# A change to a kernel

A Trainium2 kernel in raw Bass. Each change is traced through the code before it is run; then its result is given, and at the end why.

## The inputs

From the reference program:

~~~python
D_MODEL = 1024
BATCH = 1
SEQ = 512
DEPTH = 2
CHUNK = 64
Q_BLOCK = 128
RMS_EPS = 1e-6
ROPE_THETA = 500000.0
MLA_ROPE_THETA = 10000.0
MACARON_WEIGHT = 0.5
N_MOD = 9
D_FF = 2816
FOX_HEADS = 8
FOX_HD = 64
FOX_GATE_BIAS = 3.0
DSA_HEADS = 8
DSA_HD = 64
DSA_ROT = DSA_HD // 4
IDX_HEADS = 4
IDX_HD = 64
IDX_ROT = IDX_HD // 4
DSA_TOPK_MAX = 256
MLA_HEADS = 8
MLA_NOPE = 128
MLA_ROPE = 64
MLA_V = 128
MLA_Q_LORA = 384
MLA_KV_LORA = 256
MLA_DOWN = MLA_Q_LORA + MLA_KV_LORA + MLA_ROPE
HYB_SIZES = (FOX_HEADS * FOX_HD, FOX_HEADS * FOX_HD, FOX_HEADS * FOX_HD, FOX_HEADS,
             DSA_HEADS * DSA_HD, DSA_HEADS * DSA_HD, DSA_HEADS * DSA_HD,
             IDX_HEADS * IDX_HD, IDX_HEADS, IDX_HD)
HYB_IN = sum(HYB_SIZES)
HYB_OUT = FOX_HEADS * FOX_HD + DSA_HEADS * DSA_HD
N_EVEN = (DEPTH + 1) // 2
N_ODD = DEPTH // 2
D_FF_2 = 4 * D_MODEL
EPS = 1e-6
NEG_BIG = -1e30
M_HEADS = 4
M_DIM = D_MODEL // 16
M_WIDTH = M_HEADS * M_DIM
M_CONV = 4
M_CHUNK = 128
def setup_inputs(seed=0):
    out = dict(first_inputs(seed))
    for name, value in second_inputs(seed + 1).items():
        if name != "x":
            out[name + "_2"] = value
    return out
def setup_inputs(seed=0):
    import zlib
    import numpy as np
    out = dict(_drawn_inputs(seed))
    spreads = {}
    factors = {'norm_g': 5.083,
     'fox_b_f': 3.504,
     'mla_q_norm': 8.0,
     'mla_kv_norm': 8.0,
     'mlstm_norm_g_2': 8.0,
     'diff_q_norm_g_2': 7.515,
     'diff_k_norm_g_2': 7.57,
     'diff_subln_g_2': 4.37,
     'hgrn_lb_param_2': 3.283,
     'hgrn_norm_g_2': 8.0}
    for name, (base, spread) in spreads.items():
        noise = np.random.default_rng([zlib.crc32(name.encode()), seed]).standard_normal(out[name].shape)
        drawn = base * np.exp(spread * noise) if base else spread * noise
        out[name] = __import__('jax').numpy.asarray(drawn.astype(out[name].dtype))
    for name, factor in factors.items():
        out[name] = (out[name] * factor).astype(out[name].dtype)
    return out
~~~

## The kernel

This version passes the check below. Parts that the changes do not touch are left out, as marked.

~~~python
import math
from contextlib import ExitStack
import numpy as np
import concourse.bass as bass
from concourse import mybir
F32 = mybir.dt.float32
F32R = mybir.dt.float32r
I32 = mybir.dt.int32
U32 = mybir.dt.uint32
ALU = mybir.AluOpType
ACT = mybir.ActivationFunctionType
AX = mybir.AxisListType
P = 128
T = 512
# ... lines 15 to 24 left out
NEG = -1e30
LOWEST = -3e38
RMS_EPS = 1e-6
FOX_H = 8
DSA_H = 8
# ... lines 30 to 32 left out
DUO_STEPS = (FOX_H + DSA_H) // 2 * 4
DIFF_H = 4
RING = 4
# ... lines 36 to 65 left out
        for ch, per in chains:
# ... lines 67 to 80 left out
        self.it, self.per, self.base = None, 0, 0
    def enter(self, per):
        self.base, self.per = self.n, per
# ... lines 84 to 86 left out
        self.it = None
# ... lines 88 to 102 left out
    def got(self, name, n=1):
        self.seen[name] = self.seen.get(name, 0) + n
        self.eng.wait_ge(self.sems(name), self.seen[name])
# ... lines 106 to 117 left out
    def __init__(self, high, first, late=0, gates=None):
        self.high, self.first, self.late, self.gates = high, first, late, gates
# ... lines 120 to 125 left out
FQ, FK, DQ, DK, IQ, IK, GT, FV, DV = 0, 4, 8, 12, 16, 18, 19, 20, 24
HYB_TURN = ((IQ, IQ + 1), (IK,), (DQ, DQ + 1), (DQ + 2, DQ + 3), (DK, DK + 1), (DK + 2, DK + 3))
HYB_TURNS = 11
CQ, CKV, KR, QN, QR, KN, MV = 0, 3, 5, 6, 14, 18, 26
XQ, XK, XO, AQ, AK, HQ, HF, HG, GI, GF, XV, AV, HV, SP = 0, 2, 4, 6, 10, 14, 16, 18, 20, 21, 22, 24, 28, 30
def build(nc, x, small, consts, consts2, pos, adab, w, out):
    with ExitStack() as ctx:
        sems = {}
        def s(name):
            if name not in sems:
                sems[name] = ctx.enter_context(nc.semaphore(name))
            return sems[name]
# ... lines 138 to 143 left out
        def over(name, shape, base, chunk=0):
            return nc.alloc_sbuf_tensor_at(name, shape, F32R, offset=place[base] + 4 * T * chunk)
        h = sb("h", [P, DC, T])
        u = sb("u", [P, DC, T])
        big = sb("big", [P, 32, T])
        wk = sb("wk", [P, 6, T])
        tabs = sb("tabs", [P, 4, T])
        ring = sb("ring", [P, RING, SLAB])
        S = sb("S", [P, 2, T])
        E = sb("E", [P, 4, T])
# ... lines 154 to 162 left out
        tmp = sb("tmp", [P, 2, 2 * T])
        rt = sb("rt", [P, T])
        rstd = sb("rstd", [P, T])
        sq = sb("sq", [P, 2, T])
        st = sb("st", [P, 64])
        stat = sb("stat", [P, 4, 4])
# ... lines 169 to 172 left out
        row_of = sb("row_of", [P, 8], F32R)
        u_lo = over("u_lo", [P, DC, T], "u")
        Z = nc.alloc_sbuf_tensor_at("Z", [P, 4, T], F32, offset=place["rt"])
# ... lines 176 to 182 stand in the diff
        posi = big[:, 24, :].bitcast(I32)
        sqa = wk[:, 3, :]
        tmpf = tmp[:, :, :].rearrange("p a b -> p (a b)")
# ... lines 186 to 192 left out
        XBS = ctx.enter_context(nc.psum_tensor("XB", [P, 4, T], F32))
        XB = [XBS[:, i, :] for i in range(4)]
# ... lines 195 to 228 left out
        OD = [tabs[:, 0:3, :].rearrange("p a b -> p (a b)").rearrange("p (j t) -> p j t", j=2),
              wk[:, 0:3, :].rearrange("p a b -> p (a b)").rearrange("p (j t) -> p j t", j=2)]
        def cc(name, a=0, n=None):
            t, (o, wd) = (cst, COFF[name]) if name in COFF else (cst2, COFF2[name])
            return t[:, o + a:o + (wd if n is None else a + n)]
        rt4 = st[:, 54:58]
        R = tabs[:, 3, :]
        mean4, first4 = st[:, 0:4], st[:, 8:12]
        def square_home(c, late, second=False):
            if second:
                return tabs[:, 2 + c % 2, :] if c else rt[:, :]
            return sq[:, c % 2, :] if c else rstd[:, :] if late else sqa
        def square_bank(c):
# ... lines 242 to 264 stand in the diff
            return sm[:, SOFF[name][0] + a:SOFF[name][0] + a + n]
        def blk(b):
            return slice(b * P, (b + 1) * P)
        def half(i):
            return slice(64 * (i % 2), 64 * (i % 2) + 64)
# ... lines 270 to 273 left out
        mv = [vals(MV + 2 * i, 256) for i in range(3)] + [tmpf[:, 0:1024].rearrange("p (t c) -> p t c", c=256)]
        xv, av, hv = vals(XV, 256), vals(AV, T), vals(HV, 256)
        def ffn_order(up, down, ada, more=0):
# ... lines 277 to 292 left out
        for name, n, width, _, two in ORDER:
# ... lines 294 to 321 left out
        def beside(pl, name):
# ... lines 323 to 332 left out
        SLAB_ORDER = {"hyb": HYB_ORDER, "in0": IN_ORDER, "in1": IN_ORDER}
# ... lines 334 to 345 left out
        def _(sp):
            pl = Place(sp, s)
            def load_ada(a, it):
# ... lines 349 to 353 left out
                src = w["ada"][a] if isinstance(it, int) else w["ada"][it * RING + a]
                sp.dma_start(ada_in[:, a % 2, :], src).then_inc(s(f"ada_in{a % 2}"), 16)
# ... lines 356 to 378 left out
            for name, n, width, _, _ in ORDER:
# ... lines 380 to 387 left out
                def load(k, it):
                    slab = pl.slab + k
                    if slab >= RING:
                        sp.wait_ge(s("lin_done"), at(slab - RING + 1, it, RING))
                        src = w[name][SLAB_ORDER[name][k] if name in SLAB_ORDER else k] if isinstance(it, int) \
                            else w[name][it * RING + k]
                        sp.dma_start(ring[:, slab % RING, 0:width], src).then_inc(s(f"w_in{slab % RING}"), 16)
# ... lines 395 to 408 left out
        def _(pe):
            pl = Place(pe, s)
            def mm(o, lhsT, rhs, start=True, stop=True):
                return pe.matmul(o, lhsT=lhsT, rhs=rhs, start=start, stop=stop)
# ... lines 413 to 418 left out
            def linear(name, kind, src, after=None, fresh=None, amid=None):
# ... lines 420 to 531 left out
            def mixed(name):
                ready = set()
                def src(c):
# ... lines 535 to 539 left out
            def input_of(high):
                def src(c):
# ... lines 542 to 554 left out
            def hidden_src(n, per=1):
# ... lines 556 to 558 left out
                def src(c):
# ... lines 560 to 564 left out
            def ffn(up, down):
                src, fresh = norm(u_hi1, up == "gu00")
# ... lines 567 to 570 left out
            def rotate(chunks, weights):
                for i, c in enumerate(chunks):
                    if pl.rope + i >= 2:
                        pe.wait_ge(s("rope_done"), pl.rope + i - 1)
                    mm(XB[1 + (pl.rope + i) % 2][:, :], weights, big[:, c, :]).then_inc(s("rot_done"), 1)
                pl.rope += len(chunks)
            def diff_attention(l, score, val, beside):
                n_units = DIFF_H * NB
                u0, p0, h0 = 2 * l * n_units, pl.prob, pl.head
                for n in range(n_units + 3):
                    if n < n_units:
                        hh, qb = divmod(n, NB)
                        for m in range(2):
# ... lines 584 to 586 left out
                            score(hh, m, qb, XB[k % 3]).then_inc(s("diff_scores"), 1)
# ... lines 588 to 597 left out
                    if n >= 3:
                        i = n - 3
                        hh, qb = divmod(i, NB)
                        if qb == 0 and h0 + hh >= 2:
                            pe.wait_ge(s("o_taken"), h0 + hh - 1)
# ... lines 603 to 631 left out
            src, fresh = norm(u_hi1)
            def index_products(first):
                pe.wait_ge(s("rope_done"), 3)
                pe.wait_ge(s("iw_taken"), 1)
                pe.wait_ge(s("cum_ready"), 1)
                for n in range(first, first + 2):
                    qb, i = n // IDX_H + 1, n % IDX_H
                    if n >= 2:
# ... lines 640 to 654 stand in the diff
                    pe.wait_ge(s(f"lin_taken{g % 2}"), g // 2 + 1)
                    for b in range(NB):
                        last = mm(XB[3][:, 4 * b:4 * b + 4], big[64:68, GT, blk(b)], cc("ident")[64:68, 64:68])
# ... lines 658 to 687 stand in the diff
                    if 0 <= n - 2 < n_steps:
                        k, qb = pl.duo + n - 2, (n - 2) % NB
                        if k >= 1:
                            pe.wait_ge(s("duo_pt"), k)
                        pe.wait_ge(s("duo_probs"), 2 * (k + 1))
                        for j in range(2):
                            for b in range(qb + 1):
                                last = pe.transpose(LP[1][:, j, blk(b)], E[:, 2 * (k % 2) + j, blk(b)], cc("ident"))
                        last.then_inc(s("duo_transposed"), 1)
                    if n >= 3:
                        k, (g, qb) = pl.duo + n - 3, divmod(n - 3, NB)
                        if qb == 0 and wide:
                            pe.wait_ge(s("o_taken"), pl.head + 2 * g)
                        elif qb == 0 and pl.head + g >= 2:
                            pe.wait_ge(s("o_taken"), pl.head + g - 1)
                        pe.wait_ge(s("duo_pt"), k + 1)
                        pt = sq if k % 2 else ET
                        for b in range(qb + 1):
                            for j in range(2):
                                o = LP[0][:, j, blk(qb)] if wide else LP[0][half(j), (pl.head + g) % 2, blk(qb)]
                                last = mm(o, val(2 * g + j, b), pt[:, j, blk(b)], start=b == 0, stop=b == qb)
                        last.then_inc(s("pv_duo"), 1)
                pl.duo += n_steps
# ... lines 711 to 723 stand in the diff
                return v[:, b, 64 * i:64 * i + 64]
            def banks_free(n):
                if n == 2:
                    pl.groups_taken()
            duo_attention((FOX_H + DSA_H) // 2, duo_scores, duo_values, banks_free)
            pe.wait_ge(s("o_taken"), pl.head)
            linear("hybo", "fm", mixed("hybo"))
# ... lines 731 to 733 left out
            src, fresh = norm(u_hi1)
# ... lines 735 to 778 left out
            def mla_scores(g, qb, banks):
                W = (qb + 1) * P
                for j in range(2):
                    mm(banks[j][:, 0:W], big[:, QN + 2 * g + j, blk(qb)], big[:, KN + 2 * g + j, 0:W], stop=False)
                for j in range(2):
                    mm(banks[j][:, 0:W], big[half(j), QR + g, blk(qb)], big[half(j), KR, 0:W], start=False)\
                        .then_inc(s("duo_scores"), 1)
            pe.wait_ge(s("rope_done"), pl.rope)
# ... lines 787 to 792 left out
            for l in range(DEPTH):
                src, fresh = late_norm(twice=l == 0, gates=l)
# ... lines 795 to 813 left out
                def level(step):
# ... lines 815 to 821 left out
                    for cp in range(2):
# ... lines 823 to 825 left out
                        for b in range(NB):
                            for j in range(2):
                                r, bank = half(j), XB[2 * cp + j]
# ... lines 829 to 934 left out
                def weighted(n):
# ... lines 936 to 938 left out
                    for j in range(2):
                        hh = 2 * cp + j
# ... lines 941 to 983 left out
                src = mixed(f"wo{l}")
# ... lines 985 to 1031 left out
                src, fresh = late_norm()
# ... lines 1033 to 1036 left out
        def _(act):
            pl = Place(act, s)
            def f(o, i, fn, **kw):
                return act.activation(o, i, fn, **kw)
            def high(q, it=0):
# ... lines 1042 to 1046 left out
                f(used_part(q, w_high(q, width)), used_part(q, ring[:, slot, 0:width]), ACT.Copy).then_inc(s("w_high"), 1)
            def high_quarter(q, i):
# ... lines 1049 to 1051 left out
                f(quarter(w_high(q, width), i), quarter(ring[:, slot, :], i), ACT.Copy).then_inc(s("wo_high"), 1)
            def high_mixed(name, c, n=1):
                o = mixed_high(name, c)
                if n == 1:
                    f(o, u[:, c, :], ACT.Copy).then_inc(s("mix_high"), 1)
                else:
                    f(big_r[:, AV + c:AV + c + n, :], u[:, c:c + n, :], ACT.Copy).then_inc(s("mix_high"), n)
            def layer(name, take=None, last=False, behind=None):
                n = WIDTH[name][0]
                def body(k, it):
                    if take:
                        take(k, it)
                    if k or name != "hyb":
                        high(pl.cut + k + 2, it)
                    if behind:
                        behind(k)
                slab_loop(act, n - 2, body, peel=n if name in SLAB_ORDER else None)
                for k in (n - 2, n - 1):
                    if take:
                        take(k, 0)
                    if not last:
                        high(pl.cut + k + 2)
                    if behind:
                        behind(k)
                pl.slab += n
                pl.group += n
                pl.cut += n
            def high_input(dst, shift=None):
                for c in range(DC):
                    act.wait_ge(s("u_scaled"), pl.tu + c + 1)
                    if shift is None:
                        f(dst[:, c, :], u[:, c, :], ACT.Copy).then_inc(s("u_high"), 1)
# ... lines 1084 to 1087 left out
            def late_chunk(c, gains, twice):
                f(u_hi2[:, c, :], h[:, c, :], ACT.Copy, scale=gains[:, c:c + 1]).then_inc(s("u_high"), 1)
# ... lines 1090 to 1092 left out
                if twice:
                    if c >= 3:
                        act.wait_ge(s("second_added"), c - 2)
                    f(square_home(c, True, True), h[:, c, :], ACT.Square, scale=sp_("final_g", c)).then_inc(s("seconds"), 1)
# ... lines 1097 to 1104 left out
            def late_rms(gains, per=1, cut_at=(7,), twice=False):
# ... lines 1106 to 1118 left out
                f(rt4, XB[1][:, 0:NB], ACT.Sqrt, scale=1.0 / D, bias=cc("eps")).then_inc(s("rt_ready"), 1)
                pl.norm += 1
                if twice:
                    pl.got("second_mean")
                    f(mean4, mean4, ACT.Sqrt, bias=cc("eps")).then_inc(s("second_root"), 1)
            def hrms(per=1, cut_at=(7,)):
# ... lines 1125 to 1143 left out
                f(rt4, XB[1][:, 0:NB], ACT.Sqrt, scale=1.0 / D, bias=cc("eps")).then_inc(s("rt_ready"), 1)
                pl.norm += 1
            def ffn(l, j, up, down, per=1):
# ... lines 1147 to 1151 left out
                for part in "ab":
                    g0, s0 = pl.group, pl.slab
                    def silu(k, it):
                        act.wait_ge(s("lin_done"), at(s0 + k + 1, it, RING))
                        p = (g0 + k) % 2
                        f(tmp[:, p, 0:T], LP[p][:, 0, :], ACT.Silu).then_inc(s("silu_done"), 1)
                    layer(up + part, silu)
                    pl.low += FC // 2
                    if up + part == "gu11a":
                        pl.got("second_raw")
                        f(st[:, 22:26], st[:, 18:22], ACT.Exp).then_inc(s("second_exp"), 1)
                        pl.got("second_raw")
                        f(st[:, 46:50], st[:, 42:46], ACT.Exp).then_inc(s("second_exp"), 1)
                    layer(down + part, last=part == "b",
                          behind=final_chunk if down + part == "dn11b" else angles if up + part == "gu00a" else None)
            def angles(k):
                for i in range(4) if k == DC - 1 else ():
                    pl.got("ang_ready")
                    f(tabs[:, i, :], big[:, ANGLES[i], :], ACT.Sin).then_inc(s("tab_ready"), 1)
            def diff_attention(l, beside):
                n_units = DIFF_H * NB
                u0, p0 = 2 * l * n_units, pl.prob
                for n in range(n_units + 2):
                    if n < n_units:
                        W = (n % NB + 1) * P
                        if n >= 2:
                            act.wait_ge(s("probs_done"), p0 + n - 1)
                        for m in range(2):
                            k = 2 * n + m
                            act.wait_ge(s("diff_max"), u0 + k + 1)
                            f(E[:, k % 4, 0:W], S[:, m, 0:W], ACT.Exp, scale=-1.0, bias=stat[:, k % 4, 0:1],
                              accum_out=stat[:, k % 4, 1:2]).then_inc(s("diff_exp"), 1)
                    if n >= 2:
# ... lines 1185 to 1188 left out
                        f(ET[:, i % 2, 0:W], XB[3][:, 0:W], ACT.Copy).then_inc(s("pt_done"), 1)
                    beside(n)
                pl.prob += n_units
            def duo_attention(pairs, beside=None, behind=None):
                n_steps = pairs * NB
                for n in range(n_steps + 2):
                    if n >= 2:
                        k, W = pl.duo + n - 2, ((n - 2) % NB + 1) * P
                        act.wait_ge(s("duo_transposed"), k + 1)
                        if k >= 2:
                            act.wait_ge(s("pv_duo"), k - 1)
                        pt = sq if k % 2 else ET
                        f(pt[:, :, 0:W], LP[1][:, :, 0:W], ACT.Copy).then_inc(s("duo_pt"), 1)
                    if n < n_steps:
                        k, W = pl.duo + n, (n % NB + 1) * P
# ... lines 1204 to 1210 stand in the diff
                    if behind:
                        behind(n)
                pl.duo += n_steps
# ... lines 1214 to 1222 left out
            def index_relus(first):
                for n in range(first, first + 2):
                    act.wait_ge(s("idx_done"), n + 1)
                    f(idx_bank(n), idx_bank(n), ACT.Relu, scale=0.125).then_inc(s("idx_relu"), 1)
            def hyb_take(k):
                g, c = pl.group + k, 2 * HYB_ORDER[k]
                act.wait_ge(s("lin_done"), pl.slab + k + 1)
                if c == IK:
                    o = LP[g % 2][:, 0, :]
                    f(sp_("foxb")[32:40, :], sp_("foxb")[0:8, :], ACT.Copy)
                    f(big[0:32, GT, :], o[64:96, :], ACT.Copy)
                    f(big[32:40, GT, :], o[64:72, :], ACT.Copy)
                    f(big[64:68, GT, :], o[96:100, :], ACT.Copy)
                    f(big[0:64, IK, :], o[0:64, :], ACT.Copy)
                    f(big[64:128, IK, :], o[0:64, :], ACT.Copy).then_inc(s(f"lin_taken{g % 2}"), 1)
                    return
# ... lines 1239 to 1246 stand in the diff
                if k == 2:
                    pl.got("gate_abs")
# ... lines 1249 to 1263 stand in the diff
            def behind_heads(n):
                if n % NB == 3 and n >= 7 and n < 32:
                    cut_output("hybo", n // NB - 1)
# ... lines 1267 to 1270 left out
            duo_attention((FOX_H + DSA_H) // 2, None,
                          behind_heads)
            cut_output("hybo", 7)
            layer("hybo", last=True)
# ... lines 1275 to 1287 left out
            def round_latents(k):
                act.wait_ge(s(f"lin_taken{(first + k) % 2}"), (first + k) // 2 + 1)
                for c in ((0, 1), (2, 3), (4,))[k]:
                    f(latent_high(c), big[:, c, :], ACT.Copy).then_inc(s("latent_high"), 1)
# ... lines 1292 to 1302 left out
            def beside_heads(n):
# ... lines 1304 to 1314 left out
            for l in range(DEPTH):
# ... lines 1316 to 1320 left out
                def squares_of(k, it):
# ... lines 1322 to 1330 left out
                    if k == 1:
                        f(gate_rest(0), XB[2][64:68, :], ACT.Copy)
                        f(gate_rest(1), XB[2][96:100, :], ACT.Copy).then_inc(s("gates_moved"), 1)
# ... lines 1334 to 1337 left out
                def level_exp(step):
                    pl.got("x_ready")
                    z = Z[:, 2 * (step % 2):2 * (step % 2) + 2, :]
                    f(z, z, ACT.Exp).then_inc(s("ex_ready"), 1)
# ... lines 1342 to 1346 left out
                def behind_slab(k):
                    if k == 2:
                        qk_root(0)
                    if k == 4:
                        pl.got("gate_abs")
                        f(gate_row(4), gate_row(4), ACT.Exp, scale=-1.0).then_inc(s("scalar_chain"), 1)
                        pl.got("scalar_chain")
                        f(gate_row(4), gate_row(4), ACT.Ln, bias=1.0).then_inc(s("gate_ln"), 1)
                        qk_root(1)
                    if k == 5:
                        slab_taken(k)
                        f(big[:, SP:SP + 2, :], big[:, HF:HF + 2, :], ACT.Sigmoid, scale=-1.0).then_inc(s("scalar_chain"), 1)
# ... lines 1359 to 1367 left out
                    if k == 7:
                        pl.got("em_log")
                        f(gate_row(0), gate_row(0), ACT.Exp, scale=-1.0).then_inc(s("em_rows"), 1)
# ... lines 1371 to 1389 left out
                def memory_exp(n):
# ... lines 1391 to 1394 left out
                    for j in range(2):
                        hh = 2 * cp + j
                        f(E[:, 2 * (n % 2) + j, 0:T - b * P], Z[:, hh, b * P:T], ACT.Exp,
                          bias=tokw[:, 4 * b + hh:4 * b + hh + 1]).then_inc(s("me_done"), 1)
                def beside_maps(n):
                    if n == 9:
                        pl.got("h_mix")
                        f(tabs[:, 0:2, :], u[:, 6:8, :], ACT.Square).then_inc(s("mix_squared"), 1)
                        square_head(0, wk[:, 0, :])
                    if n in (10, 12):
                        pl.got("g_ready")
                        f(Z[:, n - 10:n - 8, :], LP[1][:, :, :], ACT.Copy).then_inc(s("g_taken"), 1)
# ... lines 1407 to 1417 left out
                for n in range(2, 2 * NB):
                    memory_exp(n)
                    high_quarter(pl.cut + (n - 1) // 4, (n - 1) % 4)
                    if n == 2:
                        pl.got("mix_summed")
                        f(mix_col(0), XB[3][:, 0:32], ACT.Sqrt, scale=1.0 / P, bias=cc("eps")).then_inc(s("mix_root"), 1)
# ... lines 1424 to 1455 left out
        def _(gp):
# ... lines 1457 to 1462 left out
            def layer(name, take=None, last=False, behind=None):
                n = WIDTH[name][0]
                def body(k, it):
                    if take:
                        take(k, it)
                    if k or name != "hyb":
                        rest(pl.cut + k + 2, it)
                    if behind:
                        behind(k)
                slab_loop(gp, n - 2, body, peel=n if name in SLAB_ORDER else None)
                for k in (n - 2, n - 1):
                    if take:
                        take(k, 0)
                    if not last:
                        rest(pl.cut + k + 2)
                    if behind:
                        behind(k)
                pl.group += n
                pl.cut += n
            def low_hidden(n, per):
                g0, first = pl.group, pl.low
                pl.low += n // per
                def take(k, it):
# ... lines 1486 to 1490 left out
                    src = tmp[:, p, (2 - per) * T:2 * T].rearrange("p (a b) -> p a b", a=per)
# ... lines 1492 to 1626 left out
        def _(dve):
# ... lines 1628 to 1665 left out
            def take(name, body, before=None):
                n = WIDTH[name][0]
                n_ada = beside(pl, name)
                def one(k, it):
# ... lines 1670 to 1801 left out
            def second_block_constants():
# ... lines 1803 to 1842 left out
                dve.nop().then_inc(s("second_raw"), 1)
# ... lines 1844 to 1894 left out
            def turn(chunks, t, cosines):
                for i, c in enumerate(chunks):
                    k = pl.rope + i
                    sines = XB[1 + k % 2][:, :]
                    dve.wait_ge(s("rot_done"), k + 1 - HYB_TURNS)
                    link(tt(sines, t, sines, ALU.mult))
                    dve.wait_ge(s("rope_cos"), k + 1)
                    tt(big[:, c, :], sines, cosines[:, k % 2, :], ALU.add).then_inc(s("rope_done"), 1)
                pl.rope += len(chunks)
                dve.wait_ge(s("rope_done"), pl.rope)
            def diff_attention(l, dst, lam, beside):
# ... lines 1906 to 1910 left out
                for n in range(n_units + 3):
                    if n < n_units:
                        W = (n % NB + 1) * P
# ... lines 1914 to 1937 left out
            def duo_attention(pairs, bias, dst, beside=None, wide=False):
                n_steps = pairs * NB
                def out_of(g):
                    dve.wait_ge(s("pv_duo"), pl.duo + (g + 1) * NB)
                    for j in range(2) if wide else ():
                        dve.tensor_copy(u[:, dst + 2 * g + j, :], LP[0][:, j, :]).then_inc(s("o_taken"), 1)
                    if not wide:
                        dve.tensor_copy(u[:, dst + g, :], LP[0][:, (pl.head + g) % 2, :]).then_inc(s("o_taken"), 1)
                for n in range(n_steps + 3):
# ... lines 1947 to 1953 stand in the diff
                                dve.wait_ge(s("duo_exp"), 2 * (k - 2) + j + 1)
                            dve.tensor_tensor_reduce(
                                out=duo_masked(k)[:, j, 0:W], in0=XB[e][:, 0:W], in1=bias(2 * g + j, qb, W), scale=1.0,
                                scalar=-LOWEST, op0=ALU.add, op1=ALU.min, accum_out=stat[:, e, 0:1])\
                                .then_inc(s("duo_max"), 1)
                    if 1 <= n <= n_steps:
                        k, W = pl.duo + n - 1, ((n - 1) % NB + 1) * P
                        e = 2 * (k % 2)
                        dve.wait_ge(s("duo_exp"), 2 * (k + 1))
                        link(dve.reciprocal(stat[:, e:e + 2, 3:4], stat[:, e:e + 2, 1:2]))
                        for j in range(2):
                            ts(E[:, e + j, 0:W], E[:, e + j, 0:W], stat[:, e + j, 3:4], None, ALU.mult)\
                                .then_inc(s("duo_probs"), 1)
                    if beside:
                        beside(n)
                    if n >= 3 and (n - 2) % NB == 0:
                        out_of((n - 2) // NB - 1)
                pl.duo += n_steps
                pl.head += 2 * pairs if wide else pairs
# ... lines 1973 to 1980 left out
            tt(mod[:, 0:2 * UP0], XB[3][:, 0:2 * UP0], modb[:, 0:2 * UP0], ALU.add).then_inc(s("ada_done"), UP0)
            ffn(0, 0, "gu00", "dn00")
            dve.wait_ge(s("const_in"), 32)
            pl.got("tab_ready", 4)
            link(dve.tensor_reduce(turn_sign, cc("rot16"), AX.X, ALU.add))
            link(ts(tabs[:, 0, :], tabs[:, 0, :], turn_sign, -1.0, ALU.mult, ALU.mult))
            for r in (0, 32):
                link(dve.tensor_copy(row_of[r:r + 32, :], cc("ident", r, 8)[r:r + 32, :]))
            mod_in(0, 1)
            def gates_high():
                r40, g = slice(0, 40), pl.group + 1
                dve.wait_ge(s(f"lin_taken{g % 2}"), g // 2 + 1)
                link(ts(hyb_row(0), big[r40, GT, :], sp_("foxb")[r40, :], None, ALU.add))
                link(ts(hyb_row(1), hyb_row(0), 0.0, None, ALU.min))
                stt(hyb_row(2), hyb_row(0), -1.0, hyb_row(0), ALU.mult, ALU.max).then_inc(s("gate_abs"), 1)
            def gates_sum():
                pl.got("gate_ln")
                link(tt(gate_logs, hyb_row(1), gate_logs, ALU.subtract))
                link(dve.tensor_tensor_scan(hyb_row(1), ones_row(slice(0, 40)), gate_logs, 0.0, ALU.mult, ALU.add))
                low = slice(32, 40)
                link(ts(cum_parts[0:40, :], hyb_row(1), 1.0, None, ALU.mult))
                tt(cum_parts[low, :], sq[low, 1, :], cum_parts[low, :].bitcast(F32), ALU.subtract)\
                    .then_inc(s("cum_ready"), 1)
            def index_sums(first):
                for n in range(first, first + 2):
                    qb, i = n // IDX_H + 1, n % IDX_H
                    sc = select_tile(qb)
                    dve.wait_ge(s("idx_relu"), n + 1)
                    iwc = tokw[:, 4 * qb + i:4 * qb + i + 1]
                    before = sc if i else cc("chunk", T - (qb + 1) * P, (qb + 1) * P)
                    stt(sc, idx_bank(n), iwc, before, ALU.mult, ALU.add).then_inc(s("idx_used"), 1)
                    dve.wait_ge(s("idx_used"), n + 1)
            def select(r):
                qb, i = 1 + r // (TOPK // 8), r % (TOPK // 8)
                W, sc = (qb + 1) * P, select_tile(qb)
                work, eq = tmpf[:, 1152:1152 + W], wk[:, 5, 0:W] if qb == 3 else tmpf[:, 1664:1664 + W]
                src = work if i else sc
                link(dve.max(st[:, 0:8], src))
                if i < TOPK // 8 - 1:
                    link(dve.match_replace(work, st[:, 0:8], src, LOWEST))
                    return
                thr = st[:, 7:8]
                link(ts(work, sc, thr, 0.0, ALU.is_gt, ALU.add, accum_out=st[:, 8:9]))
                link(ts(st[:, 9:10], st[:, 8:9], -1.0, float(TOPK), ALU.mult, ALU.add))
                link(ts(eq, sc, thr, None, ALU.is_equal))
# ... lines 2026 to 2032 stand in the diff
                for c in HYB_TURN[k]:
                    r = pl.rope
                    sines = XB[1 + r % 2][:, :]
                    link(dve.stream_shuffle(sines, big[:, c, :], TURNED))
                    link(tt(sines, tabs[:, 0, :], sines, ALU.mult))
                    dve.wait_ge(s("rope_cos"), r + 1)
                    tt(big[:, c, :], sines, big[:, 22 + r % 2, :], ALU.add).then_inc(s("rope_done"), 1)
                    pl.rope += 1
                dve.wait_ge(s("rope_done"), pl.rope)
# ... lines 2042 to 2056 left out
            value_tokens = tokens([fv[:, :, 0:256], fv[:, :, 256:512], dv[:, :, 0:256], dv[:, :, 256:512]])
            def hybv_taken(k, it, p):
                value_tokens(k, it, p)
# ... lines 2060 to 2079 stand in the diff
                if n in (22, 23, 24, 26):
# ... lines 2081 to 2087 stand in the diff
            ffn(0, 2, "gu01", "dn01")
            ffn(1, 0, "gu10", "dn10")
            mod_in(1, 1)
            def latents(k, it, p):
                pl.got("latent_squared")
                for i, (c, g) in enumerate((((0, sp_("q_norm", 0)), (1, sp_("q_norm", 1))),
# ... lines 2094 to 2104 left out
            def scaled(dst0, tile):
                def body(k, it, p):
                    tt(big[:, dst0 + 2 * k:dst0 + 2 * k + 2, :], LP[p][:, :, :],
                       tile.unsqueeze(1).to_broadcast([P, 2, T]), ALU.mult).then_inc(s(f"lin_taken{p}"), 1)
# ... lines 2109 to 2125 left out
            def values_taken(k, it, p):
                tt(mv[k], LPF[p].rearrange("p (t c) -> p t c", c=256),
                   latent_root(1).unsqueeze(2).to_broadcast([P, NB, 256]), ALU.mult).then_inc(s(f"lin_taken{p}"), 1)
# ... lines 2129 to 2144 left out
            for l in range(DEPTH):
# ... lines 2146 to 2161 left out
                def gates_end():
# ... lines 2163 to 2168 left out
                    dve.nop().then_inc(s("em_log"), 1)
                    link(ts(gate_row(1), gate_row(4), -1.0, None, ALU.mult))
                    dve.nop().then_inc(s("gates_rows"), 1)
                def turn_qk(k):
                    g = pl.group - 1 + k
                    dve.wait_ge(s(f"lin_taken{g % 2}"), g // 2 + 1)
                    for i in range(2):
# ... lines 2176 to 2180 left out
                        tt(big[:, c, :], sines, Z[:, r % 2, :], ALU.add).then_inc(s("rope_done"), 1)
                    pl.rope += 2
                    dve.wait_ge(s("rope_done"), pl.rope)
# ... lines 2184 to 2216 left out
                def exponents(step):
                    b, p = 1 << (step - 1), 2 * (step % 2)
                    Bv, X = (t.rearrange("p c (j i b) -> p (c j) i b", i=2, b=b)
# ... lines 2220 to 2222 left out
                    tt(X[:, :, 1, :], Bv[:, :, 1, :], ref, ALU.subtract).then_inc(s("x_ready"), 1)
# ... lines 2224 to 2324 left out
                def memory_weights(n):
                    W = T - memory_step(n)[1] * P
# ... lines 2327 to 2409 left out
def _const_table(lam):
# ... lines 2411 to 2421 left out
    for name, half in (("rot16", 8), ("rot64", 32)):
# ... lines 2423 to 2438 left out
        same = i[:, None] // (2 * b) == i[None, :] // (2 * b)
        lv.append((same & (i[:, None] // b % 2 == 0) & (i[None, :] // b % 2 == 1)) * 1.0)
    put("levels", np.concatenate(lv, 1))
    for name, rot, theta in (("invf16", 16, 500000.0), ("invf64", 64, 10000.0)):
        half = rot // 2
# ... lines 2444 to 2449 left out
    half = 8
# ... lines 2451 to 2460 left out
        for half in range(2):
# ... lines 2462 to 2472 left out
def kernel(**inp):
# ... lines 2474 to 2477 left out
    def put(name, v, at=0, rows=P):
# ... lines 2479 to 2497 left out
    W = {"ada": np.concatenate([_fm(a["ada_w"][l]) for l in range(DEPTH)])}
# ... lines 2499 to 2549 left out
    got = r.results[0]["out"]
    return np.ascontiguousarray(got.transpose(1, 0, 2).reshape(D, T).T)[None]
~~~

## The check

Each version is built for the chip and then run in the instruction-level simulator with its race detector on. The run must end, and the outputs must be finite and agree with the reference within bounds. A version can fail by a data race, a semaphore race, a deadlock, NaN or inf, wrong values, a read of memory that it has not written, or a refusal by the build. The simulator fills memory that was never written with NaN and refuses most reads of bytes that still belong to an earlier tile.

## Change 1, to the kernel above

~~~diff
--- before.py
+++ after.py
@@ -176,7 +176,8 @@
         u_hi1 = over("u_hi1", [P, DC, T], "big", 28)
         u_hi2 = over("u_hi2", [P, DC, T], "wk")
         kv_high = over("kv_high", [P, 2, T], "wk", 4)
-        cum_parts = over("cum_parts", [P, T], "sq")
+        cum_parts = over("cum_parts", [P, T], "rstd")
+        tmp_r = over("tmp_r", [P, 4 * T], "tmp")
         w_lo = over("w_lo", [P, RING, SLAB], "ring")
         w_hi = over("w_hi", [P, 2, SLAB], "S")
         big_r = over("big_r", [P, 32, T], "big")
@@ -242,23 +243,21 @@
             return XB[2 + c % 2][:, :] if 0 < c < DC - 2 else square_home(c, False)
         def root4(b=0, n=1):
             return st[:, 58 + b:58 + b + n]
-        def cum_tile(hh):
-            return big[:, IQ + hh - 4, :] if hh >= 4 else (rt[:, :], rstd[:, :], tabs[:, 0, :], tabs[:, 1, :])[hh]
         def hyb_row(i):
-            return (sq[0:40, 0, :], sq[0:40, 1, :], rt[0:40, :])[i]
+            return (rt[0:40, :], sq[0:40, 1, :], sq[0:40, 0, :])[i]
         gate_logs = XB[0][0:40, :]
         def idx_bank(n):
             return XB[3 * (n % 2)][:, 0:(n // IDX_H + 2) * P]
-        masks = wk[:, 4, 0:2 * P]
+        chunk_mask, causal_mask, ident_r = (kv_high[:, 0, i * P:i * P + P] for i in range(3))
         def key_gain(l):
             return st[:, 12 + l:13 + l]
         turn_sign = st[:, 14:15]
         TURNED = [8, 9, 10, 11, 12, 13, 14, 15, 0, 1, 2, 3, 4, 5, 6, 7] + list(range(16, 32))
         def duo_masked(k):
             return S if k % 2 == 0 else big[:, 28:30, :] if k < DUO_STEPS else wk[:, 0:2, :]
-        def select_tile(qb):
+        def select_tile(qb, tile=tmpf):
             o = (0, 256, 640)[qb - 1]
-            return tmpf[:, o:o + (qb + 1) * P]
+            return tile[:, o:o + (qb + 1) * P]
         def ones_row(rows, n=T):
             return cc("ones", 0, 1)[rows, :].to_broadcast([rows.stop - rows.start, n])
         def sp_(name, a=0, n=1):
@@ -640,15 +639,6 @@
                         pe.wait_ge(s("idx_used"), n - 1)
                     mm(idx_bank(n), big[half(i), IQ + i // 2, blk(qb)],
                        big[half(i), IK, 0:(qb + 1) * P]).then_inc(s("idx_done"), 1)
-            def spread_gates(first, banks):
-                if first == 0:
-                    pl.got("cum_ready")
-                    pe.wait_ge(s("rope_done"), HYB_TURNS)
-                for i, bank in enumerate(banks):
-                    if first + i >= 2:
-                        pe.wait_ge(s("cum_taken"), first + i - 1)
-                    mm(bank[:, :], row_of[0:40, first + i:first + i + 1].to_broadcast([40, P]),
-                       cum_parts[0:40, :]).then_inc(s("cum_spread"), 1)
             def index_and_rope(k):
                 if k == 2:
                     g = pl.group + 1
@@ -658,30 +648,34 @@
                     last.then_inc(s("iw_raw"), 1)
                 if 3 <= k < 9:
                     index_products(2 * (k - 3))
-                if k >= 8:
-                    spread_gates(2 * k - 16, [XB[1], XB[2]])
             linear("hyb", "fm", src, after=index_and_rope, fresh=fresh)
             pl.rope += HYB_TURNS
-            linear("hybv", "tm", src, after=lambda k: spread_gates(4 + 2 * k, [XB[1], XB[2]]) if k < 2 else None)
+            linear("hybv", "tm", src)
             def fox_scores(g, qb, banks):
                 W, d = (qb + 1) * P, slice(qb * P, (qb + 1) * P)
                 for j in range(2):
                     mm(banks[j][:, 0:W], big[half(j), FQ + g, blk(qb)], big[half(j), FK + g, 0:W], stop=False)
                 for j in range(2):
-                    mm(banks[j][:, d], cc("ident"), masks[:, P:2 * P], start=False)\
-                        .then_inc(s("duo_scores"), 1)
+                    one = row_of[0:40, 2 * g + j:2 * g + j + 1].to_broadcast([40, P])
+                    mm(banks[j][:, 0:W], one, cum_parts[0:40, 0:W], start=False, stop=False)
+                for j in range(2):
+                    mm(banks[j][:, d], ident_r, causal_mask, start=False).then_inc(s("duo_scores"), 1)
             def dsa_scores(g, qb, banks):
                 W = (qb + 1) * P
                 for j in range(2):
-                    mm(banks[j][:, 0:W], big[half(j), DQ + g, blk(qb)], big[half(j), DK + g, 0:W])\
+                    mm(banks[j][:, 0:W], big[half(j), DQ + g, blk(qb)], big[half(j), DK + g, 0:W], stop=False)
+                for j in range(2):
+                    mm(banks[j][:, 0:W], ident_r, select_tile(qb, tmp_r) if qb else chunk_mask, start=False)\
                         .then_inc(s("duo_scores"), 1)
             def duo_attention(pairs, scores, val, beside=None, wide=False):
                 n_steps = pairs * NB
                 for n in range(n_steps + 3):
                     if n < n_steps:
                         k = pl.duo + n
-                        if k >= 2:
+                        if k >= 2 and wide:
                             pe.wait_ge(s("duo_max"), 2 * (k - 1))
+                        elif k >= 2:
+                            pe.wait_ge(s("duo_exp"), 2 * (k - 1))
                         scores(n // NB, n % NB, XB[2 * (k % 2):2 * (k % 2) + 2])
                         if beside:
                             beside(n)
@@ -711,13 +705,14 @@
                 pl.head += 2 * pairs if wide else pairs
             pe.wait_ge(s("rope_done"), pl.rope)
             pe.wait_ge(s("idx_used"), 3 * IDX_H)
-            pe.wait_ge(s("cum_taken"), 8)
             pl.got("masks_ready")
             FOX_G = FOX_H // 2
             def duo_scores(g, qb, banks):
                 if g < FOX_G:
                     fox_scores(g, qb, banks)
                 else:
+                    if g == FOX_G and qb == 0:
+                        pl.got("masks_ready")
                     dsa_scores(g - FOX_G, qb, banks)
             def duo_values(hh, b):
                 v, i = (fv, hh) if hh < FOX_H else (dv, hh - FOX_H)
@@ -1204,7 +1199,7 @@
                         for j in range(2):
                             e = 2 * (k % 2) + j
                             act.wait_ge(s("duo_max"), 2 * k + j + 1)
-                            f(E[:, e, 0:W], duo_masked(k)[:, j, 0:W], ACT.Exp, scale=-1.0, bias=stat[:, e, 0:1],
+                            f(E[:, e, 0:W], duo_masked(k)[:, j, 0:W] if k >= DUO_STEPS else XB[e][:, 0:W], ACT.Exp, scale=-1.0, bias=stat[:, e, 0:1],
                               accum_out=stat[:, e, 1:2]).then_inc(s("duo_exp"), 1)
                         if beside:
                             beside(n)
@@ -1239,8 +1234,6 @@
                 f(big[:, c:c + 2, :], LP[g % 2][:, :, :], ACT.Copy, scale=-0.125 if c in (FK, FK + 2, DK, DK + 2) else 1.0)\
                     .then_inc(s(f"lin_taken{g % 2}"), 1)
             def gates_and_index(k, it):
-                if k == 9:
-                    take_gates(0, [XB[1], XB[2]])
                 if k >= 4:
                     index_relus(2 * (k - 4))
                 hyb_take(k)
@@ -1249,15 +1242,8 @@
                     f(hyb_row(2), hyb_row(2), ACT.Exp, scale=-1.0).then_inc(s("scalar_chain"), 1)
                     pl.got("scalar_chain")
                     f(gate_logs, hyb_row(2), ACT.Ln, bias=1.0).then_inc(s("gate_ln"), 1)
-            def take_gates(first, banks):
-                for i, bank in enumerate(banks):
-                    act.wait_ge(s("cum_spread"), first + i + 1)
-                    f(cum_tile(first + i), bank[:, :], ACT.Copy).then_inc(s("cum_taken"), 1)
-            def values_beside(k, it):
-                if k < 3:
-                    take_gates(2 + 2 * k, [XB[1], XB[2]])
             layer("hyb", gates_and_index)
-            layer("hybv", values_beside, last=True)
+            layer("hybv", last=True)
             def cut_output(name, c):
                 pl.got("o_taken")
                 high_mixed(name, c)
@@ -1947,7 +1933,14 @@
                     if n < n_steps:
                         k, (g, qb) = pl.duo + n, divmod(n, NB)
                         W = (qb + 1) * P
-                        for j in range(2):
+                        if not wide:
+                            e = 2 * (k % 2)
+                            dve.wait_ge(s("duo_scores"), 2 * (k + 1))
+                            if k >= 2:
+                                dve.wait_ge(s("duo_probs"), 2 * (k - 1))
+                            dve.tensor_reduce(stat[:, e:e + 2, 0:1], XBS[:, e:e + 2, 0:W], AX.X, ALU.min)\
+                                .then_inc(s("duo_max"), 2)
+                        for j in range(2) if wide else ():
                             e = 2 * (k % 2) + j
                             dve.wait_ge(s("duo_scores"), 2 * k + j + 1)
                             if k >= 2:
@@ -2026,7 +2019,7 @@
                 link(dve.tensor_tensor_scan(sc, ones_row(slice(0, P), W), eq, 0.0, ALU.mult, ALU.add))
                 link(stt(sc, sc, st[:, 9:10], eq, ALU.is_le, ALU.mult))
                 link(tt(sc, sc, work, ALU.add))
-                link(ts(sc, sc, NEG, -NEG, ALU.mult, ALU.add))
+                link(ts(select_tile(qb, tmp_r), sc, NEG, -NEG, ALU.mult, ALU.add))
             def turn_hyb(k):
                 g = pl.group + k
                 dve.wait_ge(s(f"lin_taken{g % 2}"), g // 2 + 1)
@@ -2060,20 +2053,14 @@
                 for r in (range(38, 44), range(44, 48), (), ())[k]:
                     select(r)
             take("hyb", hyb_taken)
-            link(ts(masks[:, P:2 * P], cc("causal", T - P, P), -1.0, None, ALU.mult))
-            link(ts(masks[:, 0:P], cc("chunk", T - P, P), -1.0, None, ALU.mult))
+            link(ts(causal_mask, cc("causal", T - P, P), -1.0, None, ALU.mult))
+            link(ts(chunk_mask, cc("chunk", T - P, P), -1.0, None, ALU.mult))
+            link(ts(ident_r, cc("ident"), 1.0, None, ALU.mult))
             dve.nop().then_inc(s("masks_ready"), 1)
             take("hybv", hybv_taken)
+            dve.nop().then_inc(s("masks_ready"), 1)
             def chunked(qb, W):
                 return cc("chunk", T - W, W)
-            def gate_tile(hh, qb, W):
-                if qb == 0:
-                    dve.wait_ge(s("cum_taken"), hh + 1)
-                return cum_tile(hh)[:, 0:W]
-            def duo_bias(hh, qb, W):
-                if hh < FOX_H:
-                    return gate_tile(hh, qb, W)
-                return select_tile(qb) if qb else masks[:, 0:P]
             def beside_heads(n):
                 if n in (16, 17, 18, 21, 25, 29):
                     rest_mixed("hybo", (16, 17, 18, 21, 25, 29).index(n))
@@ -2081,7 +2068,7 @@
                     quarter_rest(pl.cut, (22, 23, 24, 26).index(n))
                 if n in (27, 28, 30, 31):
                     quarter_rest(pl.cut + 1, (27, 28, 30, 31).index(n))
-            duo_attention((FOX_H + DSA_H) // 2, duo_bias, 0, beside=beside_heads)
+            duo_attention((FOX_H + DSA_H) // 2, None, 0, beside=beside_heads)
             rest_mixed("hybo", 6)
             rest_mixed("hybo", 7)
             residual(0, 1, "hybo")
~~~

### Trace

1. The hunks in order.
 - `cum_parts` moves from "sq" to "rstd". `tmp_r` is a new F32R name over "tmp".
 - `cum_tile` goes, and `hyb_row(0)` and `hyb_row(2)` swap places (rt, sq chunk 0). `masks` becomes three F32R blocks in wk chunk 4, columns 0:384. `select_tile` gains a `tile` argument.
 - PE: `spread_gates` goes. `fox_scores` adds a gate matmul, and its mask matmul becomes F32R. `dsa_scores` adds a mask matmul. The bank-reuse wait becomes `duo_exp` when not wide, the `cum_taken` wait goes, and a second `masks_ready` wait is added.
 - ACT: Exp reads XB directly for k < `DUO_STEPS`. `take_gates` and `values_beside` go.
 - DVE: one `tensor_reduce` min over two banks replaces two biased reduces when not wide. The last line of `select` writes `tmp_r`. The mask blocks are written, a second nop is added, and the bias functions go.

2. Gate rows. `gates_high` writes rt[0:40] (row 0), sq chunk 1 (row 1) and sq chunk 0 (row 2). ACT applies Exp to row 2 in place, waits on `scalar_chain`, and writes Ln into XB[0]. `gates_sum` updates `gate_logs` in place, scans it into row 1, then writes `cum_parts` from `hyb_row(1)`. The residual line names `sq[low, 1, :]`; is that still row 1? Yes, index 1 did not move. Both SBUF inputs of that subtract start at partition 32, the same quadrant.

3. Is rstd free from `gates_sum` until the last fox score? `gates_high` waits for the taking of the IK slab, and that slab needs all of u, so the norm's scaling is over. Previously rstd received `cum_tile(1)` around slab 9 and held it through fox attention, so only the stretch from gates to slab 9 is newly occupied. No printed line between them uses rstd: turns use XB[1], XB[2] and big 22/23, and `select` uses tmp, wk 5 and st. Lines 2042 to 2056 are left out. In attention, `pt = sq if k % 2 else ET` overwrites sq. The old place would have been destroyed at k = 1; the new one is not.

4. Who orders `cum_parts` for PE, now that `pl.got("cum_ready")` is deleted? `index_products` keeps `pe.wait_ge(s("cum_ready"), 1)` and runs for k = 3 to 8, before any fox score. The increment sits on the residual `tt`, and the `ts` before it is linked. That closes it. The rope wait survives as `pe.wait_ge(s("rope_done"), pl.rope)` after `pl.rope += HYB_TURNS`.

5. The gate matmul. `row_of[0:40, h]` is one-hot at rows h and 32+h, and rows 8..31 are zero. The moving rows 8..31 come from big[0:32, GT], which ACT writes in full, so they are finite. The product is high part plus residual, on every output partition. The shape is stationary [40,128], moving [40,W], both F32R, the pair the deleted spread used.
 Sign: FK is scaled by -0.125, so the bank holds -s + cum_j + mask, which is what bank plus bias gave before. The first matmul has start=True on 0:W and the later ones start=False in the same bank, so they accumulate. Columns outside d never receive stop=True, but the Trainium skill says `last_mm` has no effect on hardware.

6. Row tiles. The j = 1 score uses partitions 64..127 and writes bank 1; the j = 1 gate matmul uses partitions 0..39 and writes the same bank. The Trainium skill's PSUM page warns that TensorE writes from different row tiles into one bank at the same time collide. The order is qk0 (rows 0-63, bank 0), qk1 (rows 64-127, bank 1), gate0 (rows 0-39, bank 0), gate1 (rows 0-39, bank 1). gate1 shares its rows with gate0, and gate0 with qk0. The tensor engine page states that MATMULs start and end in program order and that the end of an earlier one does not come after a later one. qk1 has the length of qk0 and starts with it, so a whole gate0 stream lies between qk1 and gate1. Overlap is improbable, though no semaphore excludes it. A residual risk remains.

7. The masks. `ident_r`, `causal_mask` and `chunk_mask` are written by linked `ts` with F32R output, then the nop increments `masks_ready` to 1. Because of the links, the writes have completed before the nop. PE waits for 1 before attention. `tmp_r` blocks are written by `select`, the last r = 47 in hybv slab 1, also linked; the second nop makes 2. PE waits for 2 once, at g = 4, qb = 0, before k = 17 reads `select_tile(1, tmp_r)`. Both increments come from DVE in order and a value of 1 can only come from the first, so no wait is ambiguous.
 The final `ts` maps sc 1 to 0 and 0 to 1e30, out over in at the same addresses. wk 5 holds `eq` and does not overlap wk 4.

8. The min reduce. Input `XBS[:, e:e+2, 0:W]` is [128,2,W], output `stat[:, e:e+2, 0:1]` is [128,2,1]; X is the innermost axis, and `turn_sign` shows a kept size-1 dim being accepted. There is one PSUM input, allowed for VectorE, and the errata page allows several banks in one read. The increment of 2 keeps the count: k = 0 gives 2, k = 31 gives 64. ACT waits for 1 and 2, both met by that one step. `ada_done` with `UP0` likewise increments a compute semaphore by more than 1.

9. Bank reuse. Step k uses XB 0-1 if even, 2-3 if odd. k = 0 and 1 have no step wait, but PE has waited `idx_used` 12 (XB 0 and 3) and `rope_done` (XB 1 and 2). k = 2 waits `duo_exp` 2, both exps of step 0; k = 17 waits 32; k = 31 waits 60. ACT's exp waits on `duo_max`, so the reduce of that step has also finished. DVE reduces only after `duo_scores` 2(k+1), so both banks are written. PE at k+1 writes the other pair, so no two engines meet in one bank.

10. stat and E. Before reduce k, DVE waits `duo_probs` 2(k-1). At iteration k-1 it already waited `duo_exp` 2(k-1) and issued those probs, so the wait is met by its own past, and stat column 0 is no longer read. Exp k writes E after ACT waited `duo_transposed` for k-2. Reciprocal k-2 is linked ahead of the reduce that releases exp k. All closed.

11. Deadlock? Scores n need exp n-2. Exp n-2 needs reduce n-2 and the transposes of n-4, which PE issues in iteration n-2. Transposes n-2 need probs n-2, from DVE iteration n-1, behind reduce n-1, which needs scores n-1. Every arrow points to an earlier iteration or to an earlier stage of the same one. At the wide pass k = 32, PE waits `duo_max` 62 of 64 and DVE waits `duo_exp` 61; both are met.

12. Values. `exp(-x + min)` reads the bank and keeps the old sign. Masked entries near 1e30 give 0, and every row has an allowed key. F32R rounding touches only 0, 1, 1e30 and the already split gate.

13. Later overwriters. DVE waits for all `duo_scores`, which closes PE's reads of tmp, wk 4 and rstd, before going on. ACT's removed hooks waited only on the removed spread, and E is still reached through `duo_max` after hybv. `ident_r` is read until k = 31, whereas the old mask's last read was k = 28. A write to wk 4 by the hybo rounding in those last steps is not printed.

14. Weighing. No certain fault was found. The riskiest new access is PE's read of `cum_parts` in rstd, closed by the `cum_ready` wait in `index_products`; the row-tile neighbourhood of step 6 and the left-out users of rstd come next. The forecast is a pass.

Verdict before the run: it passes the check (chance of passing: 78 in 100).

### Result

The version failed with a data race.

~~~text
PsumBankConflict: PSUM bank conflict (core 0): PE WRITE(XB) and the earlier PE WRITE(XB) both use PSUM bank 5, partitions 0-31, and nothing orders them: the earlier instruction is PE instruction #2526 and engine PE is only synchronized with PE instructions through #2332. PSUM collision: two Tensor Engine matmuls from different row tiles (stationary operands at SBUF partitions 64 and 0, tiling mode 64x128) write the same PSUM bank quadrant (partitions 0-127 and 0-127) without ordering. The PE array runs different row tiles of one tiling mode concurrently; on trn2 this is NRT error 1004 (PSUM_COLLISION) at 4 or more fp32 columns per matmul and silently wrong sums at 1-2 columns.
Prior Instruction I-3825 :  PE Matmult out=[dt.float32@XB_set+512:[[2048, 128], [1, 128]]] in=[dt.float32@big_51_set+1050624:[[16384, 64], [1, 128]], dt.float32@big_51_set+1048576:[[16384, 64], [1, 128]]] start_tensor_calc=True stop_tensor_calc=False tile_size=(64, 128) tile_position=(64, 0) 
Current Instruction I-3827 :  PE Matmult out=[dt.float32@XB_set+512:[[2048, 128], [1, 128]]] in=[dt.float32r@cum_parts_82_set:[[512, 40], [1, 128]], dt.float32r@row_of_76_set+1:[[8, 40], [0, 128]]] start_tensor_calc=False stop_tensor_calc=False tile_size=(64, 128) tile_position=(0, 0) 
~~~

## Trying a fix

Step 6 named this pair. Instruction I-3825, "tile_position=(64, 0)", is its qk1 in `XB[1]` (PSUM bank 5); I-3827, reading `row_of_76_set+1` at position (0, 0), is its gate1. PE had synchronized with itself only through #2332. One repair is to order gate1 after qk1's completion; a semaphore does that without moving gate rows.

~~~diff
--- before.py
+++ after.py
@@ -655,6 +655,9 @@
                 W, d = (qb + 1) * P, slice(qb * P, (qb + 1) * P)
                 for j in range(2):
-                    mm(banks[j][:, 0:W], big[half(j), FQ + g, blk(qb)], big[half(j), FK + g, 0:W], stop=False)
+                    last = mm(banks[j][:, 0:W], big[half(j), FQ + g, blk(qb)], big[half(j), FK + g, 0:W], stop=False)
+                last.then_inc(s("fox_far_scored"), 1)
                 for j in range(2):
+                    if j:
+                        pl.got("fox_far_scored")
                     one = row_of[0:40, 2 * g + j:2 * g + j + 1].to_broadcast([40, P])
                     mm(banks[j][:, 0:W], one, cum_parts[0:40, 0:W], start=False, stop=False)
~~~

The j = 1 score increments `fox_far_scored`, and PE waits for that count just before gate1, in each of the 16 fox steps. The increment comes earlier in PE's own order, so no deadlock arises. The mask matmuls use 128 rows, as the passing version's did after the same score. The semaphore total is not printed, but two names went out. The left-out users of rstd and wk 4 may still hide a fault, so a pass is likely rather than sure. Chance of passing: 77 in 100.

The patched version passed the check.

The run confirms that a semaphore between the j = 1 score and gate1 satisfies the race detector, and that values and waits hold; the patched version was not run on a chip. The patch cures the fault: PE waits for that score's completion before gate1 writes. It gives up any overlap of those two matmuls in the fox steps and keeps the whole change. The printed code shows no second place to mend.

## Why change 1 failed

The deciding rule is in the message and in the Trainium skill's PSUM page: different row tiles of one tiling mode may not write one bank and quadrant unsynchronised, and software has to supply the order. A gate0 matmul in between is not synchronisation.

Before the change, the matmul after the two scores was the mask matmul with the full `cc("ident")`, 128 rows, which is not a tile of the 64-row mode.

A run on the chip could fail: the PSUM page reports error 1004 for such pairs at 4 or more fp32 columns. Whether this spacing would collide there is not run.

The trace in hindsight. Step 6 found the exact pair, then set it aside: "Overlap is improbable, though no semaphore excludes it. A residual risk remains." It replaced the required ordering with a timing estimate from gate0 and the in-order completion of matmuls. The check includes a race detector, so the absent semaphore was decisive.

The step also left the tile size of a 40-row operand unworked; the message shows 64, the same tiling mode as the 64-row score.

Step 3 is wrong that only the stretch from the gates to slab 9 is newly occupied in rstd. The old `cum_tile(1)` was read only for head 1, at g = 0, so its last read was k = 3. `cum_parts` is read in all 16 fox steps, so k = 4 to 15 is newly occupied too. This did not decide the run.

Step 14's "No certain fault was found" rests on step 6's error, and so does its ranking of the `cum_parts` read as riskier than the row tiles.

To carry over. When a change adds a matmul that writes a PSUM bank and quadrant which another matmul also writes, accumulating or not, compare the start partition and row count of the operands of both matmuls. If they are different row tiles of one mode, the writes need an explicit order, such as a semaphore wait, and in-order issue or completion on TensorE does not replace it.
